# A change to a kernel

A Trainium2 kernel in Tile. Each change is traced through the code before it is run; then its result is given, and at the end why.

## The inputs

From the reference program:

~~~python
D_MODEL = 1024
BATCH = 1
SEQ = 512
DEPTH = 2
CTX_LEN = 256
GRID_W = 64
A_WIDTH = 512
A_GROUPS = 4
CHUNK = 128
B_HEADS = 8
B_QK_DIM = 64
B_V_DIM = 2 * B_QK_DIM
B_WIDTH = B_HEADS * B_V_DIM
QK_COLS = 2 * B_HEADS * B_QK_DIM
Q_BLOCK = 128
ROPE_THETA = 10000.0
C_WIDTH = 512
CONV_W = 3
N_BRANCH = 3
D_FF = 2816
EPS = 1e-6
A_U = 0
A_V = A_U + A_WIDTH
B_Q = A_V + A_WIDTH
B_K = B_Q + QK_COLS
B_V = B_K + QK_COLS
C_IN = B_V + B_WIDTH
GATE = C_IN + 3 * C_WIDTH
IN_COLS = GATE + N_BRANCH * D_MODEL
kernel_name = 'hybrid_sgu_diffattn_shortconv_dit'
_drawn_inputs = setup_inputs
def setup_inputs(seed: int = 0) -> dict:
    key = jax.random.key(seed)
    ks = jax.random.split(key, 32)
    D = D_MODEL
    def nrm(k, shape, scale):
        return jax.random.normal(k, shape, jnp.float32) * scale
    return {
        'x': nrm(ks[0], (BATCH, SEQ, D), 1.0),
        'c': nrm(ks[1], (BATCH, D), 1.0),
        'ctx': nrm(ks[2], (BATCH, CTX_LEN, D), 1.0),
        'c_ctx': nrm(ks[3], (D,), 1.0),
        'ada_w': nrm(ks[4], (DEPTH, D, 6 * D), 0.5 * D ** -0.5),
        'ada_b': nrm(ks[5], (DEPTH, 6 * D), 0.02),
        'norm1_g': 1.0 + nrm(ks[6], (DEPTH, D), 0.02),
        'norm2_g': 1.0 + nrm(ks[7], (DEPTH, D), 0.02),
        'w_in': nrm(ks[8], (DEPTH, D, IN_COLS), D ** -0.5),
        'sgu_ln_g': 1.0 + nrm(ks[9], (DEPTH, A_WIDTH), 0.02),
        'sgu_w': nrm(ks[10], (DEPTH, A_GROUPS, CHUNK, CHUNK), CHUNK ** -0.5),
        'sgu_b': 1.0 + nrm(ks[11], (DEPTH, A_GROUPS, CHUNK), 0.02),
        'q_norm_g': 1.0 + nrm(ks[12], (DEPTH, B_QK_DIM), 0.02),
        'k_norm_g': 1.0 + nrm(ks[13], (DEPTH, B_QK_DIM), 0.02),
        'lam_q1': nrm(ks[14], (DEPTH, B_QK_DIM), 0.1),
        'lam_k1': nrm(ks[15], (DEPTH, B_QK_DIM), 0.1),
        'lam_q2': nrm(ks[16], (DEPTH, B_QK_DIM), 0.1),
        'lam_k2': nrm(ks[17], (DEPTH, B_QK_DIM), 0.1),
        'subln_g': 1.0 + nrm(ks[18], (DEPTH, B_V_DIM), 0.02),
        'conv_w': nrm(ks[19], (DEPTH, CONV_W, C_WIDTH), CONV_W ** -0.5),
        'w_br_a': nrm(ks[20], (DEPTH, A_WIDTH, D), A_WIDTH ** -0.5),
        'w_br_b': nrm(ks[21], (DEPTH, B_WIDTH, D), B_WIDTH ** -0.5),
        'w_br_c': nrm(ks[22], (DEPTH, C_WIDTH, D), C_WIDTH ** -0.5),
        'w_out': nrm(ks[23], (DEPTH, D, D), D ** -0.5),
        'ffn_up': nrm(ks[24], (DEPTH, D, 2 * D_FF), D ** -0.5),
        'ffn_conv_w': nrm(ks[25], (DEPTH, CONV_W, 2 * D_FF), CONV_W ** -0.5),
        'ffn_conv_b': nrm(ks[26], (DEPTH, 2 * D_FF), 0.02),
        'ffn_down': nrm(ks[27], (DEPTH, D_FF, D), D_FF ** -0.5),
    }
def setup_inputs(seed=0):
    import zlib
    import numpy as np
    out = dict(_drawn_inputs(seed))
    spreads = {}
    factors = {'norm1_g': 4.613,
     'norm2_g': 17.838,
     'sgu_ln_g': 50.845,
     'sgu_b': 50.054,
     'q_norm_g': 32.15,
     'k_norm_g': 27.687,
     'lam_q1': 3.558,
     'lam_k1': 11.266,
     'lam_q2': 3.613,
     'lam_k2': 4.852,
     'subln_g': 200.0,
     'ffn_conv_b': 21.031}
    for name, (base, spread) in spreads.items():
        noise = np.random.default_rng([zlib.crc32(name.encode()), seed]).standard_normal(out[name].shape)
        drawn = base * np.exp(spread * noise) if base else spread * noise
        out[name] = __import__('jax').numpy.asarray(drawn.astype(out[name].dtype))
    for name, factor in factors.items():
        out[name] = (out[name] * factor).astype(out[name].dtype)
    return out
~~~

## The kernel

This version passes the check below. Parts that the changes do not touch are left out, as marked.

~~~python
import math
from contextlib import ExitStack
from itertools import islice
import numpy as np
import concourse.bass as bass
import concourse.tile as tile
from concourse import mybir
from concourse.masks import make_identity
F32 = mybir.dt.float32
F32R = mybir.dt.float32r
I32 = mybir.dt.int32
AF = mybir.ActivationFunctionType
ALU = mybir.AluOpType
AX = mybir.AxisListType
PSUM = bass.MemoryType.PSUM
DRAM = bass.MemoryType.DRAM
NL, NC, T, D = 512, 256, 768, 1024
NH, QD, VD = 8, 64, 128
FF = 2816
NFT = FF // 128
EPS = 1e-6
GROUPS = [(0, 8), (8, 16), (16, 22)]
C_U, C_VS, C_Q, C_K, C_V, C_C, C_G = 0, 512, 1024, 2048, 3072, 4096, 5632
PC_ADAB, PC_N1, PC_N2, PC_CW, PC_FW, PC_FB, PC_SUB, PC_LNG = 0, 48, 56, 64, 76, 208, 252, 253
PC_N = 257
RW_QG, RW_KG, RW_QS, RW_KS, RW_LAM, RW_N = 0, 64, 128, 192, 256, 512
N_HALF = 2 * (NH * 3 + 12 + 4 + 4 + 24 + 8 + 8 + 8 + 44 + 24)
N_ADA = 4 * 24
N_LAST = 3
N_VS = 2
def weave(*gens, tick=lambda: None):
    act = [[g, 0.0, float(tot)] for g, tot in gens]
    while act:
        act.sort(key=lambda e: e[1] / e[2])
        e = act[0]
        try:
            e[1] += next(e[0])
        except StopIteration:
            act.remove(e)
        tick()
class Stream:
    def __init__(self, nc, dram, pool, rbufs, sbufs):
        self.nc, self.dram, self.pool = nc, dram, pool
        self.rbufs, self.sbufs = rbufs, sbufs
        self.lo_eng, self.late = nc.vector, False
        self.keys, self.loaded, self.split, self.done, self.want = [], 0, 0, 0, 0
        self.raw, self.hl, self.pend = {}, {}, []
    def load_to(self, n):
        self.want = max(self.want, min(n, N_HALF))
        while self.loaded < min(self.want, self.done + self.rbufs):
            i = self.loaded
            t = self.pool.tile([128, 1024], F32, tag="wraw", bufs=self.rbufs, name="wraw")
            self.nc.sync.dma_start(t, self.dram[i])
            self.raw[i] = t
            self.loaded += 1
    def low(self, upto=N_HALF):
        while self.pend and self.pend[0][0] <= upto:
            i, raw, hi, lo = self.pend.pop(0)
            self.lo_eng.tensor_tensor(lo, raw, hi.bitcast(F32), ALU.subtract)
            self.done += 1
        self.load_to(0)
    def split_to(self, n):
        n = min(n, N_HALF)
        while self.split < n:
# ... lines 65 to 69 left out
            hi = self.pool.tile([128, 1024], F32R, tag="whi", bufs=self.sbufs, name="whi")
            lo = self.pool.tile([128, 1024], F32R, tag="wlo", bufs=self.sbufs, name="wlo")
            self.nc.scalar.copy(hi, raw)
            self.pend.append((i, raw, hi, lo))
            self.hl[i] = (hi, lo)
# ... lines 75 to 77 left out
    def take(self, *key, ahead=1):
        i = len(self.keys)
        self.keys.append(key)
        self.split_to(i + 1 + ahead)
        self.low(i)
        self.load_to(i + 1 + ahead + self.rbufs)
        return self.hl.pop(i)
    def ahead(self):
        i = len(self.keys) + 2
        self.split_to(i)
        self.load_to(i + self.rbufs)
class Raw:
    def __init__(self, nc, dram, pool, bufs):
        self.nc, self.dram, self.pool, self.bufs, self.limit = nc, dram, pool, bufs, 0
        self.keys, self.loaded, self.raw = [], 0, {}
    def load_to(self, n):
        while self.loaded < min(n, self.limit):
            i = self.loaded
            t = self.pool.tile([128, 1024], F32, tag="araw", bufs=self.bufs, name="araw")
            self.eng.dma_start(t, self.dram[i])
            self.raw[i] = t
            self.loaded += 1
    def start(self, pool, chunks, bufs, eng):
        self.eng = eng
        self.pool, self.bufs = pool, bufs
        self.limit = len(self.keys) + 4 * chunks
        self.load_to(len(self.keys) + min(bufs, 2))
    def take(self, *key):
        i = len(self.keys)
        self.keys.append(key)
        self.load_to(i + 1)
        return self.raw.pop(i)
class Net:
    def __init__(self, tc, d, out):
        self.tc, self.nc, self.d, self.out = tc, tc.nc, d, out
        self.later, self.pre, self.cp, self.defer = [], {}, {}, None
        self.bg = iter(())
        self.np = 0
        self.sq_eng = self.nc.vector
    def rsqrt(self, pool, v, n, tag):
        y = pool.tile([128, n], F32, tag=tag + "y", bufs=1, name="rsy")
        t = pool.tile([128, n], F32, tag=tag + "t", bufs=1, name="rst")
        nv = pool.tile([128, n], F32, tag=tag + "n", bufs=1, name="rsn")
        self.rsqrt_in(y, v, t, nv)
        return y
    def rsqrt_in(self, y, v, t, nv):
        for _ in self.rsqrt_ops(y, v, t, nv):
            pass
    def rsqrt_ops(self, y, v, t, nv):
        nc = self.nc
# ... lines 128 to 132 left out
        for _ in range(3):
# ... lines 134 to 139 left out
    def tick(self, n):
        for _ in islice(self.bg, n):
            pass
    def split(self, hi, lo, x):
        self.nc.scalar.copy(hi, x)
        self.nc.vector.tensor_tensor(lo, x, hi.bitcast(F32), ALU.subtract)
    def gemm(self, w, ks, xs, segs, pss, c0=0, first=True, last=True):
# ... lines 147 to 159 left out
    def fm(self, key, ks=None, xs=None, segs=None, w=None, c0=0, ahead=True):
        segs = segs or self.segs
        w = w or self.ws.take(*key)
        pss = [self.mm.tile([128, 512], F32, tag="mm", name="mm") for _ in segs]
        self.gemm(w, ks or list(range(8)), xs or self.h, segs, pss, c0)
        if ahead:
            self.ws.ahead()
            self.flush()
        return pss
    def flush(self):
        todo, self.later = self.later, []
        for f in todo:
            f()
    def ada_fin(self, cols, l, n):
        for s, c in enumerate(cols):
            self.nc.vector.tensor_tensor(self.mod[l][s][:, 4 * n:4 * n + 4], c,
                                         self.pc[l][:, PC_ADAB + 4 * n:PC_ADAB + 4 * n + 4], ALU.add)
    def ada_pe(self, l, n):
        nc = self.nc
        ps = self.ad.tile([128, 512], F32, tag="ad", name="ad")
# ... lines 180 to 188 left out
        rows = self.small.tile([2, 512], F32, tag="adarow", bufs=1, name="adarow")
        nc.scalar.copy(rows, ps[0:2, :])
        yield 1000
        def fin():
            pt = self.ad.tile([128, 512], F32, tag="ad", name="ad")
            for i in range(4):
                nc.tensor.transpose(pt[:, 2 * i:2 * i + 2], rows[:, i * 128:(i + 1) * 128], self.ident[0:2, 0:2])
            pv = pt[:, 0:8].rearrange("p (i s) -> p s i", s=2)
            self.ada_fin([pv[:, s, :] for s in range(2)], l, n)
        yield fin
    def ada_dve(self, l, n):
        nc = self.nc
        ns = 2 if l == 0 or n < 4 else 1
        acc = [self.ast.pool.tile([128, 512], F32, tag=f"aacc{s}", bufs=2, name="aacc") for s in range(ns)]
# ... lines 203 to 215 left out
        def fin():
            pt = self.ad.tile([128, 512], F32, tag="ad", name="ad")
            for s in range(ns):
                for i in range(4):
                    nc.tensor.matmul(pt[:, 4 * s + i:4 * s + i + 1], lhsT=acc[s][:, i * 128:(i + 1) * 128],
                                     rhs=self.ones[:, 0:1], start=True, stop=True)
            self.ada_fin([pt[:, 4 * s:4 * s + 4] for s in range(ns)], l, n)
        yield fin
    def ada_rows(self, pool):
        self.srow = pool.tile([128, 1024, 2], F32, tag="srow", bufs=1, name="srow")
        self.nc.gpsimd.dma_start(self.srow.rearrange("p k s -> p (k s)"), self.sscr[0:1, :].to_broadcast([128, 2048]))
        self.junk = lambda: pool.tile([128, 512], F32, tag="junk", bufs=1, name="junk")
    def ada_t(self, l, n):
        nc = self.nc
        ns = 2 if l == 0 or n < 4 else 1
        acc = self.small.tile([128, 3, 4], F32, tag="aacc", bufs=2, name="aacc")
# ... lines 232 to 259 left out
    def scales(self, l, which):
        ns = 2 if l == 0 or which == 0 else 1
        b0 = 24 * which
        return [(self.small.tile([128, 8], F32, tag=f"A{s}", bufs=2, name="acol"), self.mod[l][s][:, b0:b0 + 8])
                for s in range(ns)]
    def scales_set(self, sc, l, which, c0=0, c1=8):
        g = (PC_N1, PC_N2)[which]
        for s, (a, _) in enumerate(sc):
            self.nc.vector.scalar_tensor_tensor(a[:, c0:c1], self.mod[l][s][:, 24 * which + 8 + c0:24 * which + 8 + c1],
                                                1.0, self.pc[l][:, g + c0:g + c1], ALU.add, ALU.mult)
    def sq_acc(self, pool, k, x, o, m):
        nc = self.nc
        if k == 0:
            if o == 0:
                self.acc = pool.tile([128, T], F32, tag="nacc", bufs=1, name="nacc")
            nc.scalar.activation(self.acc[:, o:o + m], x, AF.Square)
        else:
            if self.defer is None:
                s = pool.tile([128, T], F32, tag="nsq", bufs=2, name="nsq")[:, :m]
            else:
                s = pool.tile([128, 256], F32, tag="nsb", bufs=2, name="nsb")[:, :m]
            nc.scalar.activation(s, x, AF.Square)
            add = lambda: self.sq_eng.tensor_tensor(self.acc[:, o:o + m], self.acc[:, o:o + m], s, ALU.add)
            if self.defer is None:
                add()
            else:
                self.defer.append(add)
    def norm_stat(self, o, m, bg=False):
        nc = self.nc
        nb = m // 128
        ps = self.ad.tile([128, 512], F32, tag="ad", name="st")
# ... lines 291 to 293 left out
        v = self.small.tile([128, nb], F32, tag=f"nv{nb}", bufs=2, name="nv")
        nc.vector.tensor_scalar(v, ps[:, 0:nb], 1.0 / D, EPS, ALU.mult, ALU.add)
        if not bg:
            return self.rsqrt(self.small, v, nb, f"n{nb}")
        y, t, nv = (self.small.tile([128, nb], F32, tag=f"n{nb}{c}", bufs=1, name="rs") for c in "ytn")
        self.bg = self.rsqrt_ops(y, v, t, nv)
        return y
    def norm_rows(self, dst, r, m):
        nc = self.nc
        ps = self.ad.tile([128, 512], F32, tag="ad", name="st")
        for b in range(m // 128):
            nc.tensor.matmul(ps[:, b * 128:(b + 1) * 128], lhsT=r[:, b:b + 1].to_broadcast([128, 128]),
                             rhs=self.ident, start=True, stop=True)
        nc.scalar.copy(dst, ps[:, :m])
    def norm_h(self):
        self.h = []
        for k in range(8):
            hh = self.slots.tile([128, T], F32R, tag=f"H{2 * k}", name="hh")
            hl = self.slots.tile([128, T], F32R, tag=f"H{2 * k + 1}", name="hl")
            self.h.append((hh, hl))
    def norm_apply(self, tmp, sc, xs, rb, seg, cut=8, pre=False):
        nc = self.nc
        o, m, s = seg
        a, b = sc[s]
        def scaled(k):
            t = tmp()[:, :m]
            nc.vector.scalar_tensor_tensor(t, xs[k], a[:, k:k + 1], rb, ALU.mult, ALU.mult)
            return t
# ... lines 322 to 334 left out
    def halves(self, pkeys, segs, evac):
        ws, pss = [], []
        def step(k, part, which=None):
            o = part[0]
            for i, key in enumerate(pkeys):
# ... lines 340 to 345 left out
                if j not in pss[i]:
                    pss[i][j] = self.mm.tile([128, 512], F32, tag="mm", name="mm")
                ps = pss[i][j] if j else pss[i][0][:, o:]
                self.gemm(ws[i], [k], self.h, [part], [ps], first=(k == 0), last=(k == 7))
        def finish(part, k0):
            n = len(pkeys)
            for i, key in enumerate(pkeys):
                for k in range(k0 if type(k0) is int else k0[i], 8):
                    step(k, part, i)
                evac(key, [pss[i][j] for j in sorted(pss[i])])
                if i < n - 1:
                    self.ws.split_to(len(self.ws.keys) + i + 1)
                    self.ws.load_to(len(self.ws.keys) + i + 1 + self.ws.rbufs)
        return step, finish
    def startup(self, xp, xt, load_x, pkeys, evac):
        nc = self.nc
        pa, pb = self.parts()
        self.ast.start(xp, 2, 7, nc.sync)
        for n in (1, 1, 2, 1, 2, 1):
            for _ in range(n):
# ... lines 366 to 368 left out
        rb = xp.tile([128, T], F32, tag="rb", bufs=1, name="rb")
        ada = self.ada_chunks(self.ada_pe, [(0, 2), (0, 0)])
        g3, g1 = (self.ada_chunks(f, [(0, n)]) for f, n in ((self.ada_dve, 3), (self.ada_pe, 1)))
        def two(*gs):
            for g in gs:
                next(g)
                next(g)
        k = 0
        for i in range(16):
# ... lines 378 to 398 left out
        tmp = lambda: xp.tile([128, T], F32, tag="nsq", bufs=2, name="nt")
# ... lines 400 to 402 left out
        for _ in ada:
# ... lines 404 to 430 left out
        for _ in g1:
# ... lines 432 to 447 left out
    def parts(self):
        return [(0, 512, 0), (512, 256, 1)] if len(self.segs) == 2 else [(0, 256, 0), (256, 256, 0)]
    def boundary(self, pool, l, which, xt, pkeys, segs, evac, tail, xb=None, tmpb=None):
        parts = self.parts()
        (ao, am, _), (bo, bm, _) = parts
# ... lines 453 to 455 left out
        tmp = lambda: pool.tile([128, T], F32, tag="nsq", bufs=2, name="nt")
        rb = pool.tile([128, T], F32, tag="rb", bufs=1, name="rb")
# ... lines 458 to 464 left out
        for i, w in enumerate(ws):
            ps = self.mm.tile([128, 512], F32, tag="mm", name="mm")
            self.gemm(w, ks, xs, [parts[0]], [ps])
            resid(m0 + i, parts[0], ps)
        for i, w in enumerate(ws):
            ps = self.mm.tile([128, 512], F32, tag="mm", name="mm")
# ... lines 471 to 488 left out
        for k in range(8):
# ... lines 490 to 502 left out
            if k < 7:
                next(ga)
            for f in self.defer:
                f()
# ... lines 507 to 522 left out
        if both:
            for k in range(8):
                next(gb)
                for i, lag in enumerate((0, 2, 4)):
                    if k >= lag:
# ... lines 528 to 531 left out
    def attn_load(self, l):
        nc = self.nc
        rl = self.slots.tile([128, T], F32, tag="A7", name="rl")
        nc.gpsimd.dma_start(rl[:, 0:RW_N], self.d["rows"][l:l + 1, :].to_broadcast([128, RW_N]))
        cs = self.slots.tile([128, T], F32, tag="B0", name="cs")[:, 0:512].rearrange("p (i b c) -> p i b c", i=2, b=4)
        nc.gpsimd.dma_start(cs, self.d["rope"])
        return rl, cs
    def attn_setup(self, l, pool, rl, cs):
        nc = self.nc
        row = rl[:, 0:RW_N]
        self.cosg = pool.tile([128, 2, 8, 64], F32, tag="cosg", name="cosg")
        self.sing = pool.tile([128, 2, 8, 64], F32, tag="sing", name="sing")
        self.gqk = pool.tile([128, 2, 64], F32, tag="gqk", name="gqk")
# ... lines 545 to 553 left out
    def attn_lam(self, l, pool, rl):
        nc = self.nc
        row = rl[:, 0:RW_N]
        lt = rl[:, 512:640].rearrange("p (i c) -> p i c", i=2)
        lam = row[:, RW_LAM:RW_LAM + 256].rearrange("p (i s c) -> p i s c", i=2, s=2)
        nc.vector.tensor_tensor(lt, lam[:, :, 0, :], lam[:, :, 1, :], ALU.mult)
        ls = pool.tile([128, 2], F32, tag="ls", name="ls")
        nc.vector.tensor_reduce(ls, lt, AX.X, ALU.add)
        nc.scalar.activation(ls, ls, AF.Exp)
        self.neglam = self.small.tile([128, 1], F32, tag="neglam", bufs=2, name="neglam")
        lam_init = 0.8 - 0.6 * math.exp(-0.3 * l)
        nc.vector.tensor_scalar(self.neglam, ls[:, 1:2], ls[:, 0:1], -lam_init, ALU.subtract, ALU.add)
    def qk_proj(self, l, h, pool, st):
# ... lines 567 to 569 left out
        zs = pool.tile([128, 2, 6, 128], F32, tag="zs", bufs=1, name="zs")
        ss = pool.tile([128, 3, 8], F32, tag="ss", bufs=1, name="ss")
        def stats(c):
            q0 = 0 if l == 0 or c < 2 else 1
            sq = pool.tile([128, 2, 256], F32, tag="rt", bufs=2, name="sq")
            nc.scalar.activation(sq[:, q0:], zs[:, q0:, 2 * c:2 * c + 2, :].rearrange("p q b c -> p q (b c)"), AF.Square)
            nc.vector.tensor_reduce(ss[:, c, 4 * q0:], sq[:, q0:].rearrange("p q (s c) -> p (q s) c", c=64), AX.X, ALU.add)
        for b in range(6 if l == 0 else 4):
            ps = self.mm.tile([128, 512], F32, tag="mm", name="mm")
# ... lines 579 to 588 left out
            if b == 5:
                self.ws.ahead()
            nc.scalar.copy(zs[:, :, b, :], ps[:, :256].rearrange("p (q c) -> p q c", q=2))
            if b % 2:
                stats(b // 2)
            yield 1300
        if l == 1:
            ps = self.mm.tile([128, 512], F32, tag="mm", name="mm")
# ... lines 597 to 606 left out
            kc = pool.tile([128, 2, 4, 64], F32, tag="ry", bufs=2, name="kc").rearrange("p q s c -> p (q s c)")[:, :256]
            nc.scalar.copy(kc, ps[:, :256])
            def kc_tr():
                pt = self.mm.tile([128, 512], F32, tag="mm", name="mmT")
                for b in range(2):
                    nc.tensor.transpose(pt[:, b * 128:(b + 1) * 128], kc[:, b * 128:(b + 1) * 128], self.ident)
                nc.scalar.copy(zs[:, 1, 4:6, :], pt[:, :256].rearrange("p (b c) -> p b c", b=2))
                stats(2)
            st["kc"] = kc_tr
            yield 1300
        st["zs"], st["ss"] = zs, ss
    def qk_norm(self, l, h, pool, st):
        nc = self.nc
        ssf = st["ss"].rearrange("p c s -> p (c s)")
        if l == 1:
            nc.vector.memset(ssf[:, 16:20], 1.0)
        nc.vector.tensor_scalar(ssf, ssf, 1.0 / QD, EPS, ALU.mult, ALU.add)
        st["r"] = self.rsqrt(pool, ssf, 24, "qk")
    def qk_rope(self, l, c, pool, st):
# ... lines 626 to 631 left out
        yt = pool.tile([128, 2, 4, 64], F32, tag="ry", bufs=2, name="ry")
        y = yt[:, q0:]
        if c < 2:
            t2 = pool.tile([128, 2, 4, 64], F32, tag="rt", bufs=2, name="rt")
            cg, sg = self.cosg[:, :, 4 * c:4 * c + 4, :], self.sing[:, :, 4 * c:4 * c + 4, :]
            nc.vector.tensor_tensor(t2[:, :, :, 0:32], zn[:, :, :, 32:64], sg[:, :, :, 0:32], ALU.mult)
            nc.vector.tensor_tensor(t2[:, :, :, 32:64], zn[:, :, :, 0:32], sg[:, :, :, 32:64], ALU.mult)
            nc.vector.tensor_tensor(y, zn, cg, ALU.mult)
            nc.vector.tensor_tensor(y, y, t2, ALU.add)
        else:
            nc.vector.tensor_tensor(y, zn, self.gqk[:, q0:].unsqueeze(2).to_broadcast([128, nq, 4, 64]), ALU.mult)
        return yt, q0
    def qk_hl(self, yt, q0, pool):
        nc = self.nc
        qs = None
        if q0 == 0:
            qs = pool.tile([128, 4, 128], F32R, tag="qs", bufs=2, name="qs")
            nc.scalar.copy(qs[:, :, 0:64], yt[:, 0])
            nc.vector.tensor_tensor(qs[:, :, 64:128], yt[:, 0], qs[:, :, 0:64].bitcast(F32), ALU.subtract)
        ks = pool.tile([128, 4, 128], F32R, tag="ks", bufs=2, name="ks")
        nc.scalar.copy(ks[:, :, 0:64], yt[:, 1])
        nc.vector.tensor_tensor(ks[:, :, 64:128], yt[:, 1], ks[:, :, 0:64].bitcast(F32), ALU.subtract)
        return qs, ks
    def qk_tr(self, l, h, pool, st):
        nc = self.nc
        qT = pool.tile([128, 2, 2, T], F32R, tag="qT", bufs=1, name="qT")
        kT = [self.slots.tile([128, T], F32R, tag=f"B{1 + a}", name="kT") for a in range(2)]
        y = self.qk_rope(l, 2, pool, st)
        yield 1500
        for c in range(3):
            qs, ks = st.pop(("rope", c))
            t0 = c * 256
            for v, src in enumerate((qs, ks)):
                if src is None:
                    continue
                pt = self.mm.tile([128, 512], F32R, tag="mm", name="mmT")
# ... lines 668 to 671 left out
                if v == 0:
                    nc.scalar.copy(qT[:, 0, :, t0:t0 + 256], pf.rearrange("p (a t) -> p a t", a=2))
                    for i, j in ((0, 64), (64, 0)):
                        nc.sync.dma_start(qT[i:i + 64, 1, :, t0:t0 + 256].bitcast(F32),
                                          qT[j:j + 64, 0, :, t0:t0 + 256].bitcast(F32))
                else:
                    for a in range(2):
                        nc.scalar.copy(kT[a][:, t0:t0 + 256], pf[:, 256 * a:256 * a + 256])
            if c == 0:
                st["rope", 2] = self.qk_hl(*y, pool)
            yield 1700
        st["q"], st["k"] = qT, kT
    def v_proj(self, l, h, pool, st):
        nc = self.nc
        w = self.ws.take("v", l, h)
        zv = self.slots.tile([128, T], F32, tag="B0", name="zv")
        for o, m, _ in ((0, 512, 0), (512, 256, 1)):
            ps = self.mm.tile([128, 512], F32, tag="mm", name="mm")
# ... lines 690 to 693 left out
            if o:
                self.ws.ahead()
            nc.scalar.copy(zv[:, o:o + m], ps[:, :m])
            yield 2.6 * m
        st["zv"] = zv
    def v_tr(self, l, h, pool, st):
        nc = self.nc
        zv = st["zv"]
        vh = pool.tile([128, 6, 128], F32R, tag="vh", bufs=1, name="vh")
        vl = pool.tile([128, 6, 128], F32R, tag="vl", bufs=1, name="vl")
        st["vh"], st["vl"] = vh, vl
        for b0, nb in ((0, 4), (4, 2)):
            pt = self.mm.tile([128, 512], F32, tag="mm", name="mmT")
            for b in range(nb):
                nc.tensor.transpose(pt[:, b * 128:(b + 1) * 128], zv[:, (b0 + b) * 128:(b0 + b + 1) * 128], self.ident)
            pv = pt[:, :nb * 128].rearrange("p (b e) -> p b e", b=nb)
            nc.scalar.copy(vh[:, b0:b0 + nb, :], pv)
            nc.vector.tensor_tensor(vl[:, b0:b0 + nb, :], pv, vh[:, b0:b0 + nb, :].bitcast(F32), ALU.subtract)
            yield 430
    def c_first(self, key, pss, segs):
        _, l, b, i = key
        nc = self.nc
        if b == 1:
            self.cp[i] = self.slots.tile([128, T], F32, tag=("A4", "A5")[i], name="cp")
        for (o, m, _), ps in zip(segs, pss):
            p = self.cp[i][:, o:o + m]
            if b == 1:
                nc.scalar.copy(p, ps[:, :m])
            else:
                nc.vector.tensor_tensor(p, p, ps[:, :m], ALU.mult)
    def c_fill(self, l, pool, scr):
        nc = self.nc
        segs = self.segs
        n = sum(s[1] for s in segs)
        pc = self.pc[l]
        def half(b, i, evac, kind="c", mid=None):
            w = self.ws.take(kind, l, b, i) if kind == "c" else self.ws.take(kind, l, i)
            for o, m, _ in segs:
                ps = self.mm.tile([128, 512], F32, tag="mm", name="mm")
                for q in range(4):
                    self.gemm(w, [2 * q, 2 * q + 1], self.h, ((o, m, 0),), (ps,), first=(q == 0), last=(q == 3))
                    if mid and q == 2:
                        mid((o, m, 0))
                    if q == 3:
                        if o == segs[-1][0]:
                            self.ws.ahead()
                        evac(o, m, ps)
                    yield 2.6 * m
        def mul(dst):
            def f(o, m, ps):
                nc.vector.tensor_tensor(dst[:, o:o + m], dst[:, o:o + m], ps[:, :m], ALU.mult)
            return f
        ps = self.cp
        def first(i):
            ps[i] = self.slots.tile([128, T], F32, tag="B7", name="cp")
            return half(1, i, lambda o, m, q: nc.scalar.copy(ps[i][:, o:o + m], q[:, :m]))
        for i in range(4):
            if i > 1:
                yield first(i)
            if i:
                yield half(2, i, mul(ps[i]))
            c = pool().tile([128, T], F32, tag="cc", bufs=1, name="cc")
            def conv(seg):
                self.conv(c, ps[i], [pc[:, PC_CW + 4 * j + i:PC_CW + 4 * j + i + 1] for j in range(3)], None, [seg])
            yield half(0, i, mul(c), mid=conv)
            nc.sync.dma_start(scr[i][:, :n], c[:, :n])
        self.vg = []
        for i in range(N_VS):
            v = self.slots.tile([128, T], F32, tag=("B0", "B7")[i], name="vg")
            self.vg.append(v)
            yield half(0, i, lambda o, m, q: nc.scalar.copy(v[:, o:o + m], q[:, :m]), "vs")
    def scores(self, pool, st, t0, k0, nk):
        nc = self.nc
        mn = self.small.tile([128, 2], F32, tag="mn", bufs=2, name="mn")
        col = t0 // 128 * 8 + st["h"]
        sm = self.sm0[:, col:col + 1], self.small.tile([128, 1], F32, tag="sm", bufs=2, name="sm")
        p, ss = [], []
        for a in range(2):
            if a == 0 or nk > 512:
                s = self.sp.tile([128, 1024], F32, tag="S", name="S")
            c0 = a * nk if nk <= 512 else 0
            for v in range(2):
                for o in range(0, nk, 512):
                    m = min(512, nk - o)
                    nc.tensor.matmul(s[:, c0 + o:c0 + o + m], lhsT=st["q"][:, v, a, t0:t0 + 128],
                                     rhs=st["k"][a][:, k0 + o:k0 + o + m], start=(v == 0), stop=(v == 1))
            ss.append(s[:, c0:c0 + nk])
        if nk <= 256:
            nc.vector.tensor_reduce(mn, s[:, :2 * nk].rearrange("p (a k) -> p a k", a=2), AX.X, ALU.min)
        for a in range(2):
            if nk > 256:
                nc.vector.tensor_reduce(mn[:, a:a + 1], ss[a], AX.X, ALU.min)
            if self.np % 3 < 2:
                pa = self.slots.tile([128, T], F32, tag=f"B{3 + 2 * (self.np % 3) + a}", name="pa")
            else:
                pa = pool.tile([128, T], F32, tag=f"p{a}", bufs=1, name="pa")
            nc.scalar.activation(pa[:, :nk], ss[a], AF.Exp, bias=mn[:, a:a + 1], scale=-1.0,
                                 accum_out=sm[a])
            p.append(pa)
        self.np += 1
        return p, sm, nk
    def combine(self, p, sm, nk):
        nc = self.nc
        rc = self.small.tile([128, 1], F32, tag="rc", bufs=2, name="rc")
        nc.vector.reciprocal(rc, sm[1])
        c1 = self.small.tile([128, 1], F32, tag="c1", bufs=2, name="c1")
        nc.vector.scalar_tensor_tensor(c1, sm[0], self.neglam, rc, ALU.mult, ALU.mult)
        nc.vector.scalar_tensor_tensor(p[1][:, :nk], p[1][:, :nk], c1, p[0][:, :nk], ALU.mult, ALU.add)
        return p[1]
    def to_at(self, st, a, nk, j, pool):
        nc = self.nc
        if j == 0:
            st["ah"] = pool.tile([128, 6, 256], F32R, tag="ah", bufs=1, name="ah")
            st["al"] = pool.tile([128, 6, 256], F32R, tag="al", bufs=1, name="al")
        for b0 in range(0, nk // 128, 4):
            nb = min(4, nk // 128 - b0)
            pt = self.mm.tile([128, 512], F32, tag="mm", name="mmT")
# ... lines 811 to 814 left out
            dl = st["al"][:, b0:b0 + nb, j * 128:j * 128 + 128]
            nc.scalar.copy(dh, pv)
            nc.vector.tensor_tensor(dl, pv, dh.bitcast(F32), ALU.subtract)
    def av(self, st, kt0, nkt, yb, t0):
        nc = self.nc
        po = self.mm.tile([128, 512], F32, tag="mm", name="mmT")
        for i in range(nkt):
            vh, vl = st["vh"][:, kt0 + i, :], st["vl"][:, kt0 + i, :]
            nc.tensor.matmul(po[:, :256], lhsT=vh, rhs=st["ah"][:, i, :], start=(i == 0), stop=False)
            nc.tensor.matmul(po[:, :256], lhsT=vh, rhs=st["al"][:, i, :], start=False, stop=False)
            nc.tensor.matmul(po[:, :256], lhsT=vl, rhs=st["ah"][:, i, :], start=False, stop=(i == nkt - 1))
        nc.scalar.copy(yb[:, t0:t0 + 256], po[:, :256])
    def attn(self, l, h, pool, st):
        yb = self.slots.tile([128, T], F32, tag=f"A{h}", name="yb")
# ... lines 829 to 835 left out
        for i in range(n + 4):
# ... lines 837 to 850 left out
            yield left
    @staticmethod
    def attn_costs(l):
        return [1500] * 4 + [2500] * 4 if l else [2000] * 10
    def subln(self, l, pool):
        nc = self.nc
        segs = self.segs
# ... lines 858 to 860 left out
        zsel = pool.tile([128, T], F32R, tag="yk", name="zsel")
        nc.vector.memset(zsel.bitcast(F32)[:, 0:256], 0.0)
        nc.vector.memset(zsel.bitcast(F32)[:, 127:128], 1.0)
        def square(h):
            q = self.slots.tile([128, T], F32, tag=("B6", "B1")[h % 2], name="ssq")
            nc.scalar.activation(q[:, :n], self.yb[h][:, :n], AF.Square)
            hi = pool.tile([128, T], F32R, tag="yk", name="sqh")
            lo = pool.tile([128, T], F32R, tag="yk", name="sql")
            self.split(hi[:, :n], lo[:, :n], q[:, :n])
            sq[h] = hi, lo
# ... lines 871 to 873 left out
        pss = [self.ad.tile([128, 512], F32, tag="ad", name="ssum") for _ in segs]
# ... lines 875 to 882 left out
        v = pool.tile([128, T], F32, tag="yk", name="srs")
        for (o, m, _), ps in zip(segs, pss):
            nc.vector.tensor_scalar(v[0:8, o:o + m], ps[0:8, :m], 1.0 / VD, None, ALU.mult)
        yield 1500
        pt = self.ad.tile([128, 512], F32, tag="ad", name="ssum")
        for b in range(nb):
            nc.tensor.transpose(pt[:, b * 8:b * 8 + 8], v[0:8, b * 128:(b + 1) * 128], self.ident[0:8, 0:8])
        v2 = pool.tile([128, T], F32, tag="yk", name="srs")
        vv, w, t, nv = (v2[:, 64 * i:64 * i + 8 * nb] for i in range(4))
        y = pool.tile([128, T], F32, tag="yk", name="sry")[:, :n].rearrange("p (b c) -> p b c", c=128)
# ... lines 893 to 900 left out
        rr = self.slots.tile([128, T], F32R, tag="B7", name="rr")
        for o, m, _ in segs:
            pt = self.ad.tile([128, 512], F32, tag="ad", name="ssum")
            for b in range(m // 128):
                nc.tensor.transpose(pt[:, b * 128:(b + 1) * 128], y[:, o // 128 + b, :], self.ident)
            nc.scalar.copy(rr[:, o:o + m], pt[:, :m])
            nc.vector.tensor_tensor(rr[32:40, o:o + m], pt[32:40, :m], rr[32:40, o:o + m].bitcast(F32), ALU.subtract)
        self.rr = rr
    def subln_apply(self):
        nc = self.nc
        for h in range(8):
            sel = self.sel2[:, h:h + 1].to_broadcast([128, 128])
            for o, m, _ in self.segs:
                ps = self.mm.tile([128, 512], F32, tag="mm", name="mm")
                nc.tensor.matmul(ps[:, :m], lhsT=sel, rhs=self.rr[:, o:o + m], start=True, stop=True)
                nc.vector.scalar_tensor_tensor(self.yb[h][:, o:o + m], self.yb[h][:, o:o + m], self.subg,
                                               ps[:, :m], ALU.mult, ALU.mult)
            yield 15000
    def conv(self, dst, src, w, bias, segs, srcs=None):
        nc = self.nc
        for i, (o, m, _) in enumerate(segs):
            s = src[:, o:o + m] if srcs is None else srcs[i][:, :m]
            if bias is None:
                nc.scalar.activation(dst[:, o:o + m], s, AF.Identity, scale=w[1])
            else:
                nc.scalar.activation(dst[:, o:o + m], s, AF.Identity, scale=w[1], bias=bias)
            nc.vector.scalar_tensor_tensor(dst[:, o + 1:o + m], s[:, :m - 1], w[0], dst[:, o + 1:o + m],
                                           ALU.mult, ALU.add)
            nc.vector.scalar_tensor_tensor(dst[:, o:o + m - 1], s[:, 1:], w[2], dst[:, o:o + m - 1],
                                           ALU.mult, ALU.add)
    def load_c(self, l, pool, scr):
# ... lines 932 to 934 left out
        def load(i):
            c = self.slots.tile([128, T], F32, tag=("B0", "B2", "B3", "B0")[i], name="cl")
            self.nc.gpsimd.dma_start(c[:, :n], scr[i][:, :n])
            cl.append(c)
        for i in range(3):
            load(i)
        yield 1000
        for i in range(4):
            c = cl[i]
            yh = pool.tile([128, T], F32R, tag="yk", name="yh")
            yl = pool.tile([128, T], F32R, tag="yk", name="yl")
# ... lines 946 to 950 left out
    def branch_a(self, l, pool):
        nc = self.nc
        segs = self.segs
# ... lines 954 to 956 left out
        wst = pool.tile([128, 4, 128], F32, tag="wst", name="wst")
        nc.gpsimd.dma_start(wst, self.d["wst"][l])
        bb = pool.tile([128, 4, 128], F32, tag="bb", name="bb")
# ... lines 960 to 963 left out
        for i in range(N_VS, 4):
            pv = self.fm(("vs", l, i))
            v = self.slots.tile([128, T], F32, tag=f"B{i}", name="vg")
# ... lines 967 to 970 left out
        vt = pool.tile([128, 6, 512], F32, tag="vt", name="vt")
        mv = pool.tile([128, 6, 2], F32, tag="mv", name="mv")
        self.ya = []
        us = {}
        def ugate(g):
            pu = self.fm(("u", l, g))
            u = self.slots.tile([128, T], F32, tag=("B4", "B5")[g % 2], name="ug")
            for (o, m, _), ps in zip(segs, pu):
                nc.scalar.activation(u[:, o:o + m], ps[:, :m], AF.Gelu_apprx_tanh)
            us[g] = u
        ugate(0)
        yield 7800
        for b in range(nb):
            pt = self.mm.tile([128, 512], F32, tag="mm", name="mm")
            for i in range(4):
                nc.tensor.transpose(pt[:, i * 128:(i + 1) * 128], vg[i][:, b * 128:(b + 1) * 128], self.ident)
            nc.scalar.copy(vt[:, b, :], pt)
            st6 = pool.tile([128, 6], F32, tag="st6", bufs=2, name="st6")
            nc.vector.bn_stats(st6, vt[:, b, :])
            nc.vector.bn_aggr(mv[:, b, :], st6)
        ve = pool.tile([128, nb], F32, tag="ve", name="ve")
# ... lines 992 to 997 left out
        for g in range(4):
            mx = self.slots.tile([128, T], F32, tag=("B6", "B1")[g % 2], name="mx")
            lng = pc[:, PC_LNG + g:PC_LNG + g + 1]
            for o, m, _ in segs:
                ps = self.mm.tile([128, 512], F32, tag="mm", name="mm")
# ... lines 1003 to 1010 left out
            yh = pool.tile([128, T], F32R, tag="yk", name="yh")
            yl = pool.tile([128, T], F32R, tag="yk", name="yl")
            self.split(yh[:, :n], yl[:, :n], mx[:, :n])
            self.ya.append((yh, yl))
            if g == 0:
                lc = self.load_c(l, pool, self.cscr)
                next(lc)
            if g + 2 < 4:
                ugate(g + 2)
                yield 7800
        for _ in lc:
            pass
        yield 1300
    def gate(self, l, b, j, pool):
        nc = self.nc
        pg = self.fm(("g", l, b, j))
        s = pool.tile([128, T], F32, tag="t1", bufs=2, name="sg")
        for (o, m, _), ps in zip(self.segs, pg):
            nc.scalar.activation(s[:, o:o + m], ps[:, :m], AF.Sigmoid)
        return s
    def merge_ac(self, l, pool):
        nc = self.nc
        segs = self.segs
        n = sum(s[1] for s in segs)
        self.mp = []
        for j in range(8):
            sa = self.gate(l, 0, j, pool)
            yield 7800
            sc = self.gate(l, 2, j, pool)
            yield 7800
            w = self.ws.take("wac", l, j)
            pa = self.fm(None, ks=[0, 1, 2, 3], xs=self.ya, w=w, c0=0)
            mp = self.slots.tile([128, T], F32, tag=f"B{j}", name="mp")
# ... lines 1044 to 1051 left out
    def merge_b(self, l, pool):
        nc = self.nc
        segs = self.segs
        n = sum(s[1] for s in segs)
        ybs = []
        for h in range(8):
            yh = pool.tile([128, T], F32R, tag="yk", name="ybh")
            yl = pool.tile([128, T], F32R, tag="yk", name="ybl")
# ... lines 1060 to 1062 left out
        for j in range(8):
            sb = self.gate(l, 1, j, pool)
            yield 7800
            pb = self.fm(("wb", l, j), xs=ybs)
# ... lines 1067 to 1069 left out
            mh = self.slots.tile([128, T], F32R, tag=f"A{j}", name="mh")
            ml = self.slots.tile([128, T], F32R, tag=f"B{j}", name="ml")
            self.split(mh[:, :n], ml[:, :n], sb[:, :n])
            self.m.append((mh, ml))
            yield 7800
    def residual(self, dst, x, ps, g, j, seg):
        _, m, s = seg
        self.nc.vector.scalar_tensor_tensor(dst, ps[:, :m], self.mod[self.l][s][:, g + j:g + j + 1], x,
                                            ALU.mult, ALU.add)
    def w_out(self, l, pool, xt):
        def resid(j, p, ps):
            x = xt[j][:, p[0]:p[0] + p[1]]
            self.residual(x, x, ps, 16, j, p)
            self.sq_acc(pool, j, x, *p[:2])
        for j in range(8 - N_LAST):
            po = self.fm(("wo", l, j), xs=self.m)
            for s, ps in zip(self.segs, po):
                resid(j, s, ps)
        return [("wo", l, j) for j in range(8 - N_LAST, 8)], list(range(8)), self.m, resid
    def up(self, pool, l, v, j, pu):
        pc = self.pc[l]
        c = pool.tile([128, T], F32, tag=f"c{v}", bufs=2, name="cv")
        f = NFT * v + j
        self.conv(c, None, [pc[:, PC_FW + 44 * q + f:PC_FW + 44 * q + f + 1] for q in range(3)],
                  pc[:, PC_FB + f:PC_FB + f + 1], self.segs, pu)
        return c
    def ffn(self, l, pool, resid):
        nc = self.nc
        segs = self.segs
        n = sum(s[1] for s in segs)
        pc = self.pc[l]
        for gi, (j0, j1) in enumerate(GROUPS):
            act = []
            for j in range(j0, j1):
                cs = []
                for v in range(2):
                    c = self.pre.pop((v, j), None)
                    early = c is not None
                    if not early:
                        c = self.up(pool, l, v, j, self.fm(("up", l, v, j)))
                    cs.append(c)
                    if v == 0:
                        self.later.append(lambda c=c: nc.scalar.activation(c[:, :n], c[:, :n], AF.Silu))
                        yield 50 if early else 7800
                def glu(cs=cs, i=j - j0):
                    nc.gpsimd.tensor_tensor(cs[1][:, :n], cs[1][:, :n], cs[0][:, :n], ALU.mult)
                    ah = self.slots.tile([128, T], F32R, tag=f"A{i}", name="ah")
                    al = self.slots.tile([128, T], F32R, tag=f"B{i}", name="al")
                    self.split(ah[:, :n], al[:, :n], cs[1][:, :n])
                    act.append((ah, al))
# ... lines 1120 to 1126 left out
            for w in ws:
                pds.append([self.mm.tile([128, 512], F32, tag="mm", name="mm") for _ in segs])
# ... lines 1129 to 1141 left out
    def run(self):
        tc, nc, d = self.tc, self.nc, self.d
        S_FULL, S_LAT = ((0, 512, 0), (512, 256, 1)), ((0, 512, 0),)
        def psum_all():
            es = ExitStack()
            self.ad = es.enter_context(tc.tile_pool(name="ad", bufs=2, space=PSUM))
            self.mm = es.enter_context(tc.tile_pool(name="mm", bufs=6, space=PSUM))
            return es
        def run(g):
            for _ in g:
                pass
        with tc.tile_pool(name="const", bufs=1) as const, tc.tile_pool(name="w", bufs=1) as wp, \
                tc.tile_pool(name="slots", bufs=1) as slots, tc.tile_pool(name="scr", bufs=1, space=DRAM) as scr:
            self.slots, self.small = slots, const
            cc = const.tile([128, 8, 2], F32, name="cc")
            nc.scalar.dma_start(cc, d["cc"])
            self.silu = const.tile([128, 8, 2], F32, name="silu")
            nc.scalar.activation(self.silu, cc, AF.Silu)
            self.sscr = scr.tile([1, 2048], F32, name="sscr")
# ... lines 1161 to 1163 left out
            self.ident = const.tile([128, 128], F32, name="ident")
            make_identity(nc, self.ident)
            self.identr = const.tile([128, 128], F32R, name="identr")
            nc.scalar.copy(self.identr, self.ident)
            self.sel2 = const.tile([128, 8], F32R, name="sel2")
            nc.vector.tensor_tensor(self.sel2, self.ident[:, 0:8], self.ident[:, 32:40], ALU.add)
            self.ones = const.tile([128, 128], F32, name="ones")
            nc.vector.memset(self.ones, 1.0)
            self.pc, self.mod = [], []
            for l in range(2):
                t = const.tile([128, PC_N], F32, name=f"pc{l}")
                nc.scalar.dma_start(t, d["pcol"][l])
                self.pc.append(t)
                self.mod.append([const.tile([128, 48], F32, name=f"mod{l}{s}") for s in range(2)])
            xscr = scr.tile([8, 128, NL], F32, name="xscr")
            cscr = self.cscr = scr.tile([4, 128, T], F32, name="cscr")
            self.yb = [None] * 8
            self.sm0 = const.tile([128, 48], F32, name="sm0")
            xpool = tc.tile_pool(name="x0", bufs=1)
# ... lines 1183 to 1185 left out
            def load_x():
                t = xp.tile([128, T], F32, tag=f"x{len(xt)}", name="x")
                nc.sync.dma_start(t, d["xT"][len(xt)])
                xt.append(t)
# ... lines 1190 to 1195 left out
            for l in range(2):
# ... lines 1197 to 1199 left out
                if l:
                    gb = self.boundary(xp, l, 0, xt, ckeys(l), segs, lambda key, pss: self.c_first(key, pss, S_LAT), self.tail, xb,
                                       lambda: ap.tile([128, 512], F32, tag="rt", bufs=2, name="nt"))
# ... lines 1203 to 1207 left out
                with tc.tile_pool(name="attn", bufs=1) as ap, tc.tile_pool(name="pmm", bufs=4, space=PSUM) as self.mm, \
                        tc.tile_pool(name="ps", bufs=2, space=PSUM) as self.sp:
# ... lines 1210 to 1212 left out
                    def fill(count):
                        while count:
                            g = next(cgen, None)
                            if g is None:
                                return
                            yield from g
                            count -= 1
# ... lines 1220 to 1239 left out
                    def turn(h):
                        weave((self.qk_tr(l, h, ap, st[h]), 6800), (fill(1), chalf), tick=tick)
                        run(self.v_tr(l, h, ap, st[h]))
# ... lines 1243 to 1263 left out
                self.subg = const.tile([128, 1], F32, tag="subg", bufs=1, name="subg")
                nc.vector.tensor_scalar(self.subg, self.pc[l][:, PC_SUB:PC_SUB + 1], 1.0 - lam_init, None, ALU.mult)
                with tc.tile_pool(name="yk", bufs=16) as yk:
                    class PP:
                        def __init__(self, tmp):
                            self.tmp = tmp
                        def tile(self, shape, dt, tag=None, bufs=None, name=None):
                            if tag == "yk":
                                return yk.tile(shape, dt, tag=tag, name=name)
                            return self.tmp.tile(shape, dt, tag=tag, bufs=bufs or 1, name=name)
                    with tc.tile_pool(name="tmpa", bufs=1) as tmp:
                        pp = PP(tmp)
                        weave((self.branch_a(l, pp), 62000 - 7800 * N_VS), (self.subln(l, pp), 20000))
                    with tc.tile_pool(name="tmpb", bufs=1) as tmp:
                        pp = PP(tmp)
                        def merge():
                            yield from self.merge_ac(l, pp)
                            yield from self.merge_b(l, pp)
# ... lines 1282 to 1284 left out
                xpool = tc.tile_pool(name=f"x{l + 1}", bufs=1)
# ... lines 1286 to 1288 left out
                for k in range(8):
                    t = xp.tile([128, T], F32, tag=f"x{k}", name="x")
# ... lines 1291 to 1293 left out
                with tc.tile_pool(name="ff", bufs=1) as fp:
                    def evac(key, pss):
                        self.pre[key[2:]] = self.up(fp, l, *key[2:], pss)
                    self.boundary(xp, l, 1, xt, [("up", l, 0, 0), ("up", l, 1, 0), ("up", l, 0, 1)], self.segs, evac, tail)
                    xb = []
                    def resid(mt, s, ps, last, l=l):
                        o, m, _ = s
                        x = y = xt[mt][:, o:o + m]
                        if last and l == 0 and o:
                            if not xb:
                                for tag in ("A6", "B6", "B7"):
                                    t = slots.tile([128, T], F32, tag=tag, name="xb")
# ... lines 1306 to 1322 left out
def build(nc, shapes):
    d = {n: nc.dram_tensor(n, s, F32, kind="ExternalInput").ap() for n, s in shapes.items()}
    out = nc.dram_tensor("outT", (8, 128, NL), F32, kind="ExternalOutput").ap()
    with tile.TileContext(nc) as tc:
        net = Net(tc, d, out)
        with tc.manual_schedule():
            net.run()
    return net
SHAPES = {
# ... lines 1332 to 1334 left out
def d_perm():
    return np.array([a * 32 + s * 16 + f for s in range(2) for a in range(2) for f in range(16)])
def rope_tables():
    tok = np.arange(NL)
    pos = np.stack([tok // 64, tok % 64], 1).astype(np.float32)
    inv = (np.float32(10000.0) ** (-np.arange(16, dtype=np.float32) / np.float32(16))).astype(np.float32)
    ang = (pos[:, :, None] * inv).reshape(NL, 32).astype(np.float64)
    cos, sin = np.cos(ang).astype(np.float32), np.sin(ang).astype(np.float32)
    c = np.concatenate([cos, cos], 1)
    s = np.concatenate([-sin, sin], 1)
    t = np.stack([c, s], 0).reshape(2, 4, 128, 64)
    return np.ascontiguousarray(t.transpose(2, 0, 1, 3))
def ktile(a):
    k, n = a.shape[0] // 128, a.shape[1]
    return a.reshape(k, 128, n).transpose(1, 0, 2).reshape(128, k * n)
# ... lines 1350 to 1385 left out
def cols(a):
    return a.reshape(-1, 128).T
# ... lines 1388 to 1418 left out
def kernel(**inputs):
    import concourse.bacc as bacc
    from concourse.bass_utils import run_bass_kernel_spmd
    x = {n: np.asarray(a) for n, a in inputs.items()}
    nc = bacc.Bacc("TRN2", target_bir_lowering=False, num_devices=1)
    net = build(nc, SHAPES)
    r = run_bass_kernel_spmd(nc, [layout(x, net)], core_ids=[0])
    o = r.results[0]["outT"]
    return np.ascontiguousarray(o.reshape(D, NL).T).reshape(1, NL, D)
~~~

## The check

Each version is built for the chip and then run in the instruction-level simulator with its race detector on. The run must end, and the outputs must be finite and agree with the reference within bounds. A version can fail by a data race, a semaphore race, a deadlock, NaN or inf, wrong values, a read of memory that it has not written, or a refusal by the build. The simulator fills memory that was never written with NaN and refuses most reads of bytes that still belong to an earlier tile. Tile gives a tile its slot at its first write; tiles of one tag take their slots in the order in which the code first writes them, while other ready work may be reordered; a deadlock over slots is found when the kernel is built.

## Change 1, to the kernel above

~~~diff
--- before.py
+++ after.py
@@ -111,7 +111,7 @@
     def __init__(self, tc, d, out):
         self.tc, self.nc, self.d, self.out = tc, tc.nc, d, out
         self.later, self.pre, self.cp, self.defer = [], {}, {}, None
-        self.bg = iter(())
+        self.bg = self.convs = iter(())
         self.np = 0
         self.sq_eng = self.nc.vector
     def rsqrt(self, pool, v, n, tag):
@@ -752,11 +752,24 @@
                 yield first(i)
             if i:
                 yield half(2, i, mul(ps[i]))
-            c = pool().tile([128, T], F32, tag="cc", bufs=1, name="cc")
-            def conv(seg):
+            g = self.slots.tile([128, T], F32, tag="A6" if i < 3 else "A7", name="cg")
+            def conv(c, seg, g=g, i=i):
+                o, m, _ = seg
                 self.conv(c, ps[i], [pc[:, PC_CW + 4 * j + i:PC_CW + 4 * j + i + 1] for j in range(3)], None, [seg])
-            yield half(0, i, mul(c), mid=conv)
-            nc.sync.dma_start(scr[i][:, :n], c[:, :n])
+                nc.vector.tensor_tensor(c[:, o:o + m], c[:, o:o + m], g[:, o:o + m], ALU.mult)
+                if seg is segs[-1]:
+                    nc.sync.dma_start(scr[i][:, :n], c[:, :n])
+            def convs(conv=conv):
+                c = pool().tile([128, T], F32, tag="cc", bufs=1, name="cc")
+                for seg in segs:
+                    yield conv(c, seg)
+            def gate(i=i, g=g, convs=convs):
+                yield from half(0, i, lambda o, m, q: nc.scalar.copy(g[:, o:o + m], q[:, :m]))
+                self.convs = convs()
+                if i == 3:
+                    for _ in self.convs:
+                        pass
+            yield gate()
         self.vg = []
         for i in range(N_VS):
             v = self.slots.tile([128, T], F32, tag=("B0", "B7")[i], name="vg")
@@ -848,6 +861,8 @@
                 sc[i] = self.scores(pool, st, *seq[i])
             if 0 <= i - 1 < n:
                 am[i - 1] = self.combine(*sc.pop(i - 1))
+            if i in (1, 2):
+                next(self.convs, None)
             yield left
     @staticmethod
     def attn_costs(l):
~~~

### Trace

1. The hunks in order.
   - `self.bg = self.convs = iter(())`: a new attribute, initially an exhausted iterator.
   - `c_fill`: the gate product no longer multiplies straight from PSUM into `c`. A new slots tile `g`, tag "A6" for i = 0, 1, 2 and "A7" for i = 3, takes the gate by an ACT copy.
   - `conv` gains `c`, a multiply by `g`, and the DMA to `scr[i]` on the last segment. It moves into a generator `convs`, which allocates "cc" (bufs=1). `gate` installs that generator and drains it only for i = 3.
   - `attn`: at i = 1 and i = 2 each call advances `self.convs` once.

2. Does the Python bind correctly? `conv` takes `g=g, i=i`, `convs` takes `conv=conv`, and `gate` takes `i=i, g=g, convs=convs`. The lambda inside `gate` closes over gate's own `g`. `ps` is `self.cp`, looked up by the bound `i`. `seg is segs[-1]` compares objects drawn from the same tuple, so it is true for the last one. `next(self.convs, None)` on the initial iterator returns None. With `convs()` a generator, the first `next` runs segment 0 and the second runs segment 1. All names are bound.

3. Are the values the same? Before: `conv` into `c` from `ps[i]`, then `mul(c)` with PSUM. Now: PSUM is copied to `g` in F32, `conv` fills `c[:, o:o+m]`, then the product with `g[:, o:o+m]`. Within a segment the activation writes every column o to o+m before the two taps add. The product touches the same columns. Layer 0 has segments (0,512) and (512,256), and both are written before `nc.sync.dma_start(scr[i][:, :n], c[:, :n])` with n = 768. Layer 1 has one segment, n = 512, and one `next` completes it. The arithmetic agrees, and no byte of `c` or `g` is read before its writer.

4. Operand rules. `nc.scalar.copy(g[...], q[...])` reads PSUM and writes SBUF on ACT. `tensor_tensor(c, c, g)` is SBUF on VectorE, all starting at partition 0, so the quadrant hazard in the Trainium skill on VectorE does not arise. The old multiply had one PSUM input and this one has none. No PSUM tile or new SBUF tag is added: "cc" keeps its shape, and A6 and A7 exist already with [128, T].

5. Weight order. `half` is a generator function, so `self.ws.take` runs at its first `next`. `yield from half(0, i, ...)` preserves that, and the order of takes stays 0; 2, 0; 1, 2, 0; 1, 2, 0; vs, vs. `self.keys` grows in the same sequence. No weight is misrouted.

6. The sequence of fill generators: index 0 gate 0; 1 mul 1; 2 gate 1; 3 first 2; 4 mul 2; 5 gate 2; 6 first 3; 7 mul 3; 8 gate 3; 9 and 10 the two vs halves. That is 11. `turn(h)` prints `(fill(1), chalf)`, so one per head. The remaining three are consumed in lines left out (1220 to 1239, 1243 to 1263).

7. Can a pending conv be overwritten by a later `self.convs = convs()`? Gates are at indices 0, 2, 5, 8. A loss needs two gates finished with no i = 1, 2 trip of `attn` between them, hence at least two further fills between those trips. At one fill per turn, with `attn` following, each gate is followed by a trip pair before the next gate. If one fill precedes turn 0, index 1 falls in turn 0, attn 0 runs conv 0, and turn 1 holds gate 1. If two or more preceded it, gate 1 would land in turn 0 and conv 0 would be lost. The count before turn 0 is left out. One bound is printed: vg[0] takes tag "B0", which is also `zv`, so the vs halves follow `v_tr` of head 7.

8. Slot reuse on B7: `first(3)` first-writes a new "B7" tile while conv 2 still has to read `ps[2]`. If `first(3)` came in code before conv 2, its ACT copy would wait for a release that needs a later ACT instruction, which would be a deadlock. Gate 2 is index 5 and `first(3)` is index 6, in successive turns at the printed rate, and attn's two trips lie between. Layer 0 needs exactly two trips for two segments, and i = 1, 2 supplies two. For i = 3 the drain inside `gate` puts conv 3 before vg[1] takes B7. This closes on the printed pace.

9. Slot reuse on A6 among gates: g1's first write must follow conv 0's last read of g0, and g2 likewise conv 1. Gates 0 and 1 are two fills apart and gates 1 and 2 three apart, so at least one `attn` passes. Against `yb` with tag `A{h}`: yb[6] is first written in attn 6. With zero or one fill before turn 0, gate 2 lands in turn 5 or 4 and conv 2 in that head's attn, so A6 is free.

10. A7: `rl` holds A7 from `attn_load`, and its printed reader is `attn_lam` at the layer's start. yb[7] is first written in attn 7. With one early fill, gate 3 is index 8 in turn 7, ahead of attn 7, and its drain finishes inside `gate`. With no early fill, gate 3 would weave with attn 7 and could meet yb[7]; that would be a deadlock. The choice of A7 for i = 3 fits the first count, but the deciding lines are not printed.

11. Other owners: A4 and A5 hold `cp[0]` and `cp[1]`, now read later by conv 0 and conv 1. yb[4] and yb[5] come in heads 4 and 5, well after attn 0 and attn 1 or 2. In layer 1 "A6" also holds an `xb` tile, passed to `boundary`; gate 0's copy must come after the reads of it. Head 0's context keys need that normalised context, so the reads belong to the beginning of the layer. The exact interleaving is left out.

12. "cc" with bufs=1: the next `c` is first-written after the previous conv's DMA was already issued in code, so the wait points backward. `load_c` reads `cscr` after attention, later than conv 3. Tile orders both.

13. Weighing: names, values, operands and the printed trip counts hold. The riskiest access is `first(3)` writing B7 after the deferred conv 2, closed by `if i in (1, 2): next(self.convs, None)` with one fill per turn. What remains is a possible slot deadlock on A6 or A7 from fills in the lines left out. The forecast is that the version passes, with deadlock the likeliest alternative.

Verdict before the run: it passes the check (chance of passing: 67 in 100).

### Result

The version passed the check. It also gave the right result on a Trainium2 chip.

## Why change 1 passed

A near version deadlocked:

~~~text
DeadlockException: Deadlock detected!
Tile cp_4238 (needed by I-4300, InstTensorCopy from kernel.py::749) is waiting for a slot of tag 'B7' of pool 'slots' (bufs=1); all of that tag's slots are held by cp_2282.
Tile mmT_4350 (needed by I-4351, InstMatmult from kernel.py::708) is waiting for a slot of tag 'mm' of pool 'pmm' (bufs=4); all of that tag's slots are held by mmT_4308, mmT_4316, mm_4239, mm_4301.
If the tiles on a line above must be live at the same time, raise bufs= for their tag or give some of them another tag.
  line 1437, in kernel: net = build(nc, SHAPES)
  line 1339, in build: with tile.TileContext(nc) as tc:
~~~

From that version to this one:

~~~diff
--- before.py
+++ after.py
@@ -753,5 +753,5 @@
             if i:
                 yield half(2, i, mul(ps[i]))
-            g = self.slots.tile([128, T], F32, tag="A6" if i < 3 else "B0", name="cg")
+            g = self.slots.tile([128, T], F32, tag="A6" if i < 3 else "A7", name="cg")
             def conv(c, seg, g=g, i=i):
                 o, m, _ = seg
@@ -764,9 +764,11 @@
                 for seg in segs:
                     yield conv(c, seg)
-            yield half(0, i, lambda o, m, q: nc.scalar.copy(g[:, o:o + m], q[:, :m]))
-            self.convs = convs()
-            if i == 3:
-                for _ in self.convs:
-                    pass
+            def gate(i=i, g=g, convs=convs):
+                yield from half(0, i, lambda o, m, q: nc.scalar.copy(g[:, o:o + m], q[:, :m]))
+                self.convs = convs()
+                if i == 3:
+                    for _ in self.convs:
+                        pass
+            yield gate()
         self.vg = []
         for i in range(N_VS):
~~~

The fragile place is tag "B7", which has one slot: `first(2)` puts `cp[2]` there, and `first(3)` claims the same tag. Conv 2, now deferred, must read `cp[2]` before `first(3)` writes.

The deciding rule is how generators run, and it comes from the code: statements after a `yield` in `c_fill` execute only when `fill` next calls `next(cgen, None)`.

In the near version `self.convs = convs()` followed `yield half(0, i, ...)`. It therefore ran at the next fetch, and that same resumption went on to `yield first(3)`. The copy of `first(3)` was issued before any later `next(self.convs, None)` could run conv 2. The message shows this: `cp_4238`, needed by an `InstTensorCopy`, waits for "B7", held by `cp_2282`. The copy cannot free its PSUM tile, and the "mm" line is likely the consequence.

In the passing version the assignment is inside `gate`, after `yield from half(...)`. `yield from g` in `fill` exhausts `gate` before the turn ends, so the trips `if i in (1, 2)` emit conv 2 before the next fill fetches `first(3)`. The message does not name "B0" or "A7", so what the tag edit contributes alone is not run. The near version was never a program, so nothing of it reached a chip.

The trace in hindsight. Step 8 decided it: it named `first(3)` overwriting "B7" before conv 2 as a deadlock, which is the near version's failure. The line that step 13 quotes and step 8 relies on, `next(self.convs, None)`, is not part of the diff between the two versions; what separates them is the assignment inside `gate`, which step 1 mentions without its timing.

Step 7 is false in a detail: "If two or more preceded it, gate 1 would land in turn 0" holds for exactly two; with three, index 2 precedes turn 0.

The 11 generators and gate indices 0, 2, 5, 8 recount correctly. Steps 6 to 11 rest partly on the left-out fill schedule. The pass settles their slot doubts on A6, A7 and B7, and the lost-conv doubt of step 7, for this build.

To carry over. When deferred work is installed from a generator that yields other generators, check whether the installing statement runs at the end of the inner generator or only at the next fetch, and whether that fetch first rewrites a single-slot tile the deferred work still reads.
